# Two-layer model trunk with sparse paged attention and a state-space scan

A Trainium2 kernel in Tile, and a series of changes to it. Each change is traced through the code, then its result is given.

The kernel carries 544 token columns through an attention layer and a state-space layer, holding the residual as sixteen tiles of 128 by 544 values. `linear` streams weight blocks, splits each into an `F32R` high and low part, and accumulates three matmuls per step and column half in PSUM before an `evac` callback takes the block out. `weave` advances generators of side work, such as the parameter ops, the index scores and the scan, between groups of those matmuls. The state-space layer passes its matrices, states and outputs through the DRAM tiles `dT`, `dhs` and `dy`, which DMAs write and later load. The framework records every access to a tile, orders dependent instructions and DMAs with semaphores, and hands out pool slots as earlier tiles are released.

## The inputs

The reference program's inputs, by name, type and shape:

~~~text
x_prompt: float32 [1, 512, 2048]
x_sample: float32 [8, 4, 2048]
cache_k: float32 [1, 160, 128, 4, 128]
cache_v: float32 [1, 160, 128, 4, 128]
cache_kidx: float32 [1, 160, 128, 64]
state_ssm_re: float32 [1, 8, 128, 64]
state_ssm_im: float32 [1, 8, 128, 64]
page_table: int32 [8, 16]
p_prompt: float32 [2, 1, 512, 256]
p_sample: float32 [2, 8, 4, 256]
norm_w: float32 [2, 2048]
final_norm_w: float32 [2048]
rel_bias: float32 [32, 16]
attn_w_in: float32 [1, 2048, 6224]
attn_w_out: float32 [1, 2048, 2048]
ssm_w_in: float32 [1, 2048, 4096]
ssm_lambda_re: float32 [1, 128, 64]
ssm_lambda_im: float32 [1, 128, 64]
ssm_log_dt: float32 [1, 128]
ssm_b_re: float32 [1, 128, 64, 16]
ssm_b_im: float32 [1, 128, 64, 16]
ssm_c_re: float32 [1, 128, 16, 64]
ssm_c_im: float32 [1, 128, 16, 64]
ssm_d: float32 [1, 2048]
ssm_w_glu: float32 [1, 2048, 2048]
ssm_b_glu: float32 [1, 2048]
ssm_w_out: float32 [1, 2048, 2048]
ple_norm_w: float32 [2, 2048]
ple_w_gate: float32 [2, 2048, 2048]
ple_w_proj: float32 [2, 256, 2048]
~~~

## The kernel

This version passes the check below. Parts that the changes do not touch are left out, as marked.

~~~python
import math
from contextlib import ExitStack, nullcontext
import numpy as np
import concourse.bass as bass
import concourse.tile as tile
from concourse import mybir
from concourse.bass import IndirectOffsetOnAxis, ds
from concourse._compat import with_exitstack
F32 = mybir.dt.float32
F32R = mybir.dt.float32r
BF16 = mybir.dt.bfloat16
I32 = mybir.dt.int32
AF = mybir.ActivationFunctionType
ALU = mybir.AluOpType
AX = mybir.AxisListType
PSUM = bass.MemoryType.PSUM
P = 128
D = 2048
KB = 16
SEQ = 512
NB = 8
TS = 4
T = 544
HT = 272
PAST = 2048
NPOOL = 160
NPG = 16
TOPK_P = 128
TOPK_S = 256
EPS = 1e-6
BIG = 1e30
INADM = -3.0e38
FILL = -3.2e38
MARK = -3.4e38
QSC = 128 ** -0.5
LS = PAST + 32
W = 192
def _lay_cols(a):
    k, n = a.shape
    return np.ascontiguousarray(a.reshape(k // P, P, n // P, P).transpose(2, 1, 0, 3))
def _perm1():
    order = []
    for kr in range(8):
        k = 7 - kr
        if k < 4:
            order += [SEQ + 4 * b + k for b in range(NB)]
        order += [8 * c + k for c in range(64)]
    return np.array(order)
# ... lines 49 to 87 left out
def lay_inputs(i):
# ... lines 89 to 101 left out
    cols = lambda a: a.reshape(-1, KB, P).transpose(2, 1, 0)
    out["nw"] = np.concatenate([cols(f("norm_w")), cols(f("ple_norm_w")), cols(f("final_norm_w")),
                                cols(f("ssm_b_glu"))], axis=2)
    out["rb"] = f("rel_bias")
# ... lines 106 to 115 left out
    out["wu"] = _lay_cols(wu)
    out["wg1"] = _lay_cols(ws[:, 2048:])
    out["wglu"] = _lay_cols(f("ssm_w_glu")[0])
    out["wo1"] = _lay_cols(f("ssm_w_out")[0])
# ... lines 120 to 142 left out
OUT_SHAPES = [(KB, P, T), (4, P, T), (4, P, T), (64, T), (2, P, 64), (2, P, 64, NB)]
# ... lines 144 to 158 left out
def trunk(ctx: ExitStack, tc: tile.TileContext, a: dict, outs: list, upto: int = 99, dbg: dict = None):
    nc = tc.nc
    pe, act, dve, pool, sp = nc.tensor, nc.scalar, nc.vector, nc.gpsimd, nc.sync
    o_y, o_k, o_v, o_ki, o_sp, o_ss = outs
    dbg = dbg or {}
    def opn(st, name, bufs=1, side="left"):
        return st.enter_context(tc.tile_pool(name=name, bufs=bufs, side=side, reuse_waits="tile"))
    const = opn(ctx, "const")
    wp = opn(ctx, "wp", 3)
    xpool, tpool = [None], [None]
    plin = ctx.enter_context(tc.tile_pool(name="plin", bufs=2, space=PSUM))
    pps = ctx.enter_context(tc.tile_pool(name="pps", bufs=4, space=PSUM))
    def bank(name):
        return pps.tile([P, 512], F32, name=name, tag="ps")
    def lin2(name):
        return plin.tile([P, 2, 512], F32, name=name, tag="lin")
    def mm(out, lhsT, rhs, start, stop):
        pe.matmul(out, lhsT=lhsT, rhs=rhs, start=start, stop=stop)
    ca = const.tile([P, CA_N], F32, name="ca")
    sp.dma_start(ca, a["c_a"])
    ident = ca[:, CA_ID:CA_ID + P]
    nw = const.tile([P, KB, 6], F32, name="nw")
    sp.dma_start(nw, a["nw"])
    rstd = const.tile([P, T], F32, name="rstd")
    def halves(t):
        return t.rearrange("p (c n) -> p c n", c=2)
    rstd2 = halves(rstd)
    def new_x(pl=None):
        return ((pl or xpool[0]).tile([P, T], F32R, name="xh", tag="xh"),
                (pl or xpool[0]).tile([P, T], F32R, name="xl", tag="xl"))
    def split(x, src, wcol=None):
        xh, xl = x
        if wcol is None:
            act.activation(xh, src, AF.Copy)
            dve.tensor_tensor(xl, src, xh.bitcast(F32), op=ALU.subtract)
        else:
            act.activation(xh, src, AF.Copy, scale=wcol)
            dve.scalar_tensor_tensor(xl, src, wcol, xh.bitcast(F32), op0=ALU.mult, op1=ALU.subtract)
        return x
    def make_x(src, wcol=None, pl=None):
        return split(new_x(pl), src, wcol)
    lo_eng = [dve]
    def load_w(src, shape):
        n = shape[0] * shape[1]
        raw = wp.tile([P, 1024], F32, name="wraw", tag="wraw", bufs=2)
        hi = wp.tile([P, 1024], F32R, name="whi", tag="whi")
        lo = wp.tile([P, 1024], F32R, name="wlo", tag="wlo")
        sp.dma_start(raw[:, :n].rearrange("p (k m) -> p k m", k=shape[0]), src)
        act.activation(hi[:, :n], raw[:, :n], AF.Copy)
        lo_eng[0].tensor_tensor(lo[:, :n], raw[:, :n], hi[:, :n].bitcast(F32), op=ALU.subtract)
        return (hi[:, :n].rearrange("p (k m) -> p k m", k=shape[0]),
                lo[:, :n].rearrange("p (k m) -> p k m", k=shape[0]))
    def mm3(outs2, wh, wl, x, first, last):
        xh, xl = x
        for n, (w_, x_) in enumerate(((wh, xh), (wh, xl), (wl, xh))):
            for c in range(2):
                mm(outs2[c], w_, x_[:, c * HT:(c + 1) * HT], first and n == 0, last and n == 2)
    def linear(wsrc, X, nblk, evac, M=P, first=None):
        for m in range(nblk):
            ps = lin2("lin")
            for hf in range(2):
                wh, wl = first[hf] if first and m == 0 else load_w(wsrc(m, hf), (8, M))
                for k in range(8):
                    kk = hf * 8 + k
                    mm3([ps[:M, c, :HT] for c in range(2)], wh[:, k, :], wl[:, k, :], X[kk], kk == 0, kk == 15)
                    if kk == 15:
                        evac(m, ps[:M, :, :HT])
                    if kk % 4 == 3:
                        yield
    def wblk(w):
        return lambda m, hf: w[m][:, hf * 8:(hf + 1) * 8, :]
    def weave(main, side, rate, drain=True):
        due = 0.0
        for i, _ in enumerate(main):
            due += rate(i) / 4 if callable(rate) else rate / 4
            while due >= 1.0:
                next(side, None)
                due -= 1.0
        if drain:
            for _ in side:
                pass
    def run(gen):
        for _ in gen:
            pass
    def chain(*gens):
        for g in gens:
            yield from g
    def tmp(name):
        return tpool[0].tile([P, T], F32, name=name, tag="t")
    class Norm:
        def __init__(self, *accs):
            self.accs = accs
            self.seen = set()
        def add(self, src, which=0):
            acc, eng = self.accs[which], (dve, pool)[which]
            if which not in self.seen:
                self.seen.add(which)
                act.activation(acc, src, AF.Square)
            else:
                sq = tmp("sq")
                act.activation(sq, src, AF.Square)
                eng.tensor_tensor(acc, acc, sq, op=ALU.add)
        def rstd(self, out):
            var = self.accs[0]
            t = tmp("nr")
            for c in range(2):
                cc = slice(c * HT, (c + 1) * HT)
                ps = bank("nps")
                for i, acc in enumerate(self.accs):
                    mm(ps[:, :HT], ca[:, CA_ONE:CA_ONE + P], acc[:, cc], i == 0, i == len(self.accs) - 1)
                dve.tensor_scalar(var[:, cc], ps[:, :HT], EPS, None, op0=ALU.add)
                act.activation(out[:, cc], var[:, cc], AF.Sqrt)
                dve.reciprocal(out[:, cc], out[:, cc])
                dve.tensor_tensor(t[:, cc], out[:, cc], out[:, cc], op=ALU.mult)
                dve.tensor_tensor(t[:, cc], t[:, cc], var[:, cc], op=ALU.mult)
                dve.tensor_scalar(t[:, cc], t[:, cc], -0.5, 1.5, op0=ALU.mult, op1=ALU.add)
                dve.tensor_tensor(out[:, cc], out[:, cc], t[:, cc], op=ALU.mult)
            return out
    l0 = ctx.enter_context(ExitStack())
    up = opn(l0, "up", 17)
    def unit(name):
        return up.tile([P, T], F32, name=name, tag="u")
    dsg = tc.dram_tile([KB, P, T], F32, name="dsg")
    dh1 = tc.dram_tile([KB, P, T], F32, name="dh1")
    attn = l0.enter_context(ExitStack())
    ac = opn(attn, "ac")
    xs = ctx.enter_context(ExitStack())
    xpool[0] = opn(xs, "xp", 16, "right")
    qpad = ac.tile([P, NB, 4, 32], F32, name="qpad")
    pool.memset(qpad, 0.0)
    st0 = attn.enter_context(ExitStack())
    tpool[0] = opn(st0, "tu", 3)
    upq = opn(st0, "upq", 8)
    ac2 = opn(st0, "ac2")
    nst = st0.enter_context(ExitStack())
    n0p = opn(nst, "n0p")
    wki = lambda m, hf: a["wki"][:, hf * 8:(hf + 1) * 8, :]
    first = [load_w(wki(0, hf), (8, 80)) for hf in range(2)]
    n0 = Norm(*[n0p.tile([P, T], F32, name=f"nacc{i}") for i in range(2)])
    X = []
    for k in range(KB):
        xu = unit("xin")
        (sp if k % 2 else act).dma_start(xu, a["x"][k])
        X.append(make_x(xu, nw[:, k, 0:1]))
        n0.add(xu, int(k % 3 == 2))
    n0.rstd(rstd)
    nst.close()
    negid = ac.tile([P, P], BF16, name="negid")
    dve.tensor_scalar(negid, ident, BIG, None, op0=ALU.mult)
    nsel = [ac.tile([P, 128 * (tt + 1)], BF16, name=f"nsel{tt}") for tt in range(4)]
    expd = ac.tile([P, 4, P], BF16, name="expd")
    zb = ac.tile([P, P], BF16, name="zb")
    pool.memset(zb, 0.0)
    nsel_s = ac.tile([P, 544], BF16, name="nsel_s")
    pti = ac.tile([P, NB * NPG], I32, name="pti")
    sp.dma_start(pti, bass.AP(tensor=a["pt"].tensor, offset=a["pt"].offset, ap=[[0, P], [1, NB * NPG]]))
    idk = ac.tile([P, NB * NPG], I32, name="idk")
    dve.tensor_scalar(idk, pti, 128.0, ca[:, CA_ROW:CA_ROW + 1], op0=ALU.mult, op1=ALU.add)
    idi = ac.tile([P, 4, NPG], I32, name="idi")
# ... lines 318 to 322 left out
    HS = P * 384
    kw = tmp("kw")
    kz = [ac2.tile([P, T], F32, name=f"kz{i}") for i in range(2)]
    cb = ac2.tile([P, CB_OH], F32, name="cb")
    sp.dma_start(cb, a["c_b"][:, :CB_OH])
    dT = tc.dram_tile([P, P, P], F32, name="dT")
    z16 = ac2.tile([16, 112], F32, name="z16")
    pool.memset(z16, 0.0)
    def tables():
        cbb = tmp("cbb")
# ... lines 333 to 335 left out
        sp.dma_start(cbb[:, :512], a["c_b"][:, CB_OH:CB_EX])
        dve.tensor_copy(nsel[0], cbb[:, 384:512])
        rb = ac2.tile([32, 16], F32, name="rb")
        sp.dma_start(rb, a["rb"])
        vps = bank("vps")
        mm(vps[:16, :384], rb, cbb[:32, :384], True, True)
        vec = tmp("vec")
        act.copy(vec[:16, :384], vps[:16, :384])
        sp.dma_start(dvec, vec[:16, None, :384].to_broadcast([16, P, 384]))
    pool.memset(kz[0][64:128], 0.0)
    pool.memset(kz[1][0:64], 0.0)
    def evac_ki(m, ps):
        dve.tensor_tensor(halves(kw[:80]), ps, rstd2[:80], op=ALU.mult)
        act.copy(kz[0][0:64], kw[0:64])
        pool.dma_start(kz[1][64:128], kw[0:64])
        pool.dma_start(o_ki, kw[0:64])
    run(linear(wki, X, 1, evac_ki, M=80, first=first))
    tables()
    qi = [upq.tile([P, T], F32, name=f"qi{m}", tag="qi") for m in range(8)]
    def evac_qi(m, ps):
        dve.tensor_tensor(halves(qi[m]), ps, rstd2, op=ALU.mult)
    prm = st0.enter_context(ExitStack())
    pq = opn(prm, "pq")
    ops = []
    cnt = [0]
    def pt_(name=None):
        cnt[0] += 1
        return pq.tile([P, W], F32, name=f"pq{cnt[0]}" if name is None else name)
    def tt(o, x, y, op):
        ops.append(lambda: dve.tensor_tensor(o, x, y, op=op))
        return o
    def tsc(o, x, s1, s2, op0, op1=None):
        if op1 is None:
            ops.append(lambda: dve.tensor_scalar(o, x, s1, None, op0=op0))
        else:
            ops.append(lambda: dve.tensor_scalar(o, x, s1, s2, op0=op0, op1=op1))
        return o
    MAGIC = 12582912.0
    M_, A_, S_ = ALU.mult, ALU.add, ALU.subtract
    ni = pq.tile([P, W], I32, name="ni")
    def horner(o, x, cs):
        tsc(o, x, cs[0], cs[1], M_, A_)
        for c in cs[2:]:
            tt(o, o, x, M_)
            tsc(o, o, c, None, A_)
        return o
    tn, tr, tq = pt_(), pt_(), pt_()
    def expf(o, x):
        tsc(o, x, -87.0, 88.0, ALU.max, ALU.min)
        tsc(tn, o, 1.0 / math.log(2.0), MAGIC, M_, A_)
        tsc(tn, tn, MAGIC, None, S_)
        tsc(tr, tn, -0.693359375, None, M_)
        tt(tr, tr, o, A_)
        tsc(tq, tn, 2.12194440e-4, None, M_)
        tt(tr, tr, tq, A_)
        horner(o, tr, [1.0 / math.factorial(n) for n in range(8, -1, -1)])
        tsc(tn, tn, 127.0, 8388608.0, A_, M_)
        ops.append(lambda: dve.tensor_copy(ni, tn))
        return tt(o, o, ni.bitcast(F32), M_)
    lam = pq.tile([P, 3, W], F32, name="lam")
# ... lines 396 to 420 left out
    rec = pq.tile([P, 16, 240], F32, name="rec")
# ... lines 422 to 434 left out
    tt(den, den, tq, A_)
    ops.append(lambda: dve.reciprocal(den, den))
    tsc(am1, ar, -1.0, None, A_)
    cov = lambda r: rec[:, :, 216 + 12 * r:228 + 12 * r]
# ... lines 439 to 449 left out
    def powers():
        t3, a3, b3 = v12(tq), v12(ar), v12(ai)
        for n in range(2, 9):
            pr_, pi_, wr, wi = pwv(0, n - 1), pwv(1, n - 1), pwv(0, n), pwv(1, n)
            dve.tensor_tensor(wr, pr_, a3, op=M_)
            dve.tensor_tensor(t3, pi_, b3, op=M_)
            dve.tensor_tensor(wr, wr, t3, op=S_)
            yield
            dve.tensor_tensor(wi, pr_, b3, op=M_)
            dve.tensor_tensor(t3, pi_, a3, op=M_)
            dve.tensor_tensor(wi, wi, t3, op=A_)
            if n in (4, 8):
                e3 = pq.tile([P, 3, 16, 4], F32, name=f"e3_{n}")
                dve.tensor_copy(e3[:, 0], wr[:, :, :4])
                dve.tensor_scalar(e3[:, 1], wi[:, :, :4], -1.0, None, op0=M_)
                dve.tensor_copy(e3[:, 2], wi[:, :, :4])
                pool.dma_start(dpa[n // 4 - 1], e3.rearrange("p r m k -> p r (m k)"))
            yield
        r9 = lambda r: rec[:, :, 108 * r:108 * r + 108].rearrange("p m (n w) -> p m n w", w=12)[:, :, :, 4:]
        dve.tensor_scalar(cov(1)[:, :, 4:], cov(1)[:, :, 4:], sg, None, op0=M_)
        dve.tensor_scalar(r9(0), r9(0), nsg, None, op0=M_)
        dve.tensor_scalar(r9(1), r9(1), -1.0, None, op0=M_)
        pool.dma_start(drec.rearrange("m p c -> p m c"), rec)
    def zero_fill(kr):
        n = (7 - kr) * 16
        sp.dma_start(bass.AP(tensor=dT.tensor, offset=dT.offset + kr * 2048, ap=[[P, 16], [P * P, P], [1, n]]),
                     z16[:, None, :n].to_broadcast([16, P, n]))
    def param_ops():
        for i, op in enumerate(ops):
            op()
            if i % 14 == 13 and i < 98:
                zero_fill(i // 14)
            yield
        yield from powers()
    params = param_ops()
    weave(linear(wblk(a["wqi"]), X, 8, evac_qi), params, 24)
    prm.close()
    ip = opn(st0, "ip")
    ip2 = opn(st0, "ip2", 2)
    def prompt_scores():
        wtok, sc = [], []
        for tt in range(1, 4):
            wps = bank("wps")
            pe.transpose(wps[:, :80], kw[:80, tt * P:(tt + 1) * P], ident[:80, :80])
            w_ = ip.tile([P, 16], F32, name=f"wtok{tt}")
            act.activation(w_, wps[:, 64:80], AF.Copy, scale=1.0 / 32)
            wtok.append(w_)
        def scores(tt):
            S = P * (tt + 1)
            s = ip2.tile([P, 512], F32, name="sc")[:, :S]
            sc.append(s)
            for h in range(16):
                qps = bank("qps")
                mm(qps[:, :S], qi[h // 2][:, tt * P:(tt + 1) * P], kz[h % 2][:, :S], True, True)
                rl = ip2.tile([P, 512], F32, name="rl")
                act.activation(rl[:, :S], qps[:, :S], AF.Relu)
                wcol = wtok[tt - 1][:, h:h + 1]
                if h == 0:
                    dve.tensor_scalar(s[:, :S - P], rl[:, :S - P], wcol, None, op0=ALU.mult)
                    dve.scalar_tensor_tensor(s[:, S - P:], rl[:, S - P:S], wcol, cb[:, CB_M0:CB_M0 + P],
                                             op0=ALU.mult, op1=ALU.add)
                else:
                    dve.scalar_tensor_tensor(s, rl[:, :S], wcol, s, op0=ALU.mult, op1=ALU.add)
                if h % 2:
                    yield
        def select(tt):
            s = sc[tt - 1]
            for r in range(TOPK_P // 8):
                m8 = ip2.tile([P, 8], F32, name="m8")
                dve.max(m8, s)
                dve.match_replace(s, m8, s, MARK)
                if r % 2:
                    yield
            dve.tensor_scalar(nsel[tt], s, MARK, None, op0=ALU.is_gt)
        yield from chain(scores(1), scores(2), select(1), scores(3), select(2), select(3))
    def sample_scores():
        qbd = ip.tile([P, 4, P], F32, name="qbd")
        pool.memset(qbd, 0.0)
        qis = ip2.tile([P, 512], F32, name="rl")[:, :256].rearrange("p (m c) -> p m c", m=8)
# ... lines 529 to 542 left out
        wbf = ip.tile([P, 160], F32, name="wbd")
        pool.memset(wbf, 0.0)
        dve.scalar_tensor_tensor(wbf.rearrange("p (a b) -> p a b", a=4)[:, :, :8],
                                 wps[:, :32].rearrange("p (a b) -> p a b", a=4), 1.0 / 32,
                                 cb[:, None, CB_WM:CB_WM + 8].to_broadcast([P, 4, 8]), op0=ALU.mult, op1=ALU.mult)
        kn = ip.tile([P, 32], F32, name="kn")
        pool.tensor_tensor(kn, kz[0][:, SEQ:T], kz[1][:, SEQ:T], op=ALU.add)
        ssc = ip.tile([P, 544], F32, name="ssc")
# ... lines 551 to 553 left out
        for c in range(5):
            n = 512 if c < 4 else 32
            if c == 4:
                act.copy(ssc[:, :512], acc)
                acc = bank("sacc")
            rows = slice(32 * min(c, 3), 32 * min(c, 3) + 32)
            for pr in range(4):
                if c < 4:
                    kt = ip2.tile([P, 544], F32, name="kit", bufs=3)
                    for j in range(4):
                        pool.indirect_dma_start(kt[:, j * P:(j + 1) * P], None, a["cki"],
                                                IndirectOffsetOnAxis(ap=idi[:, pr, 4 * c + j:4 * c + j + 1], axis=0))
                else:
                    kt = kn
                qps = bank("sqps")
                mm(qps[:, :n], qbd[:, pr, :], kt[:, :n], True, True)
                rl = ip2.tile([P, 512], F32, name="rl")
# ... lines 571 to 574 left out
        wk = ip.tile([P, 544], F32, name="wk")
        lst = ip.tile([P, 256], F32, name="lst")
        src = ssc
        for r in range(32):
            m8 = lst[:, 8 * r:8 * r + 8]
            dve.max(m8, src)
            if r < 31:
                dve.match_replace(wk, m8, src, MARK)
            src = wk
            if r % 4 == 3:
                yield
        two = lambda tag: [ip2.tile([P, 512], F32, name=tag)[:32].rearrange("p (l k) -> p l k", l=2) for _ in range(2)]
# ... lines 587 to 598 left out
        tr = ip.tile([32, 2], F32, name="tr")
# ... lines 600 to 603 left out
        trb = ip.tile([P, 2], F32, name="trb")
# ... lines 605 to 607 left out
        eq, cum = wk, ip2.tile([P, 544], F32, name="kit", bufs=3)
# ... lines 609 to 618 left out
    for g in range(4):
        for b2 in range(2):
            row = 32 * g + 16 * b2
            sp.dma_start(
                bass.AP(tensor=dbs.tensor, offset=dbs.offset + row * 160, ap=[[4 * 160, 4], [160, 4], [1, 128]]),
                bass.AP(tensor=dvec.tensor, offset=dvec.offset + 4 * g * HS + 127, ap=[[383, 4], [HS, 4], [1, 128]]))
            for t in range(4):
                sp.dma_start(
                    bass.AP(tensor=dbs.tensor, offset=dbs.offset + (row + 4 * t) * 160 + 128,
                            ap=[[160, 4], [4, 8], [1, 4]]),
                    bass.AP(tensor=dvec.tensor, offset=dvec.offset + 4 * g * HS + 255 - t,
                            ap=[[HS, 4], [0, 8], [1, 4]]))
    q = []
    def evac_q(h, ps):
        q.append(unit(f"q{h}"))
        dve.scalar_tensor_tensor(halves(q[h]), ps, -QSC, rstd2, op0=ALU.mult, op1=ALU.mult)
        g, r = h // 4, h % 4
        src = q[h][:, SEQ:T].rearrange("p (b e t) -> p e b t", e=2, t=4)
        dst = qpad.rearrange("p (b e) g (f t r) -> p e f g r b t", e=2, f=2, t=4)
        for e in range(2):
            pool.tensor_copy(dst[:, e, e, g, r], src[:, e])
    def idx():
        ps_, ss_ = prompt_scores(), sample_scores()
        for i, _ in enumerate(ps_):
            if i % 2:
                next(ss_)
            yield
        yield from ss_
# ... lines 647 to 650 left out
    vtok = sgo.tile([P, 4, 512], F32, name="vtok")
    vnew = sgo.tile([32, 512], F32, name="vnew")
    kT = [sgo.tile([P, T], F32, name=f"kT{g}") for g in range(4)]
    sgs = sgo.tile([P, KB, 32], F32, name="sgs")
    osamp = sgo.tile([P, KB, 32], F32, name="osamp")
    bS = sgo.tile([P, 256], F32, name="bS")
    bN = sgo.tile([P, 32], F32, name="bN")
# ... lines 658 to 662 left out
    def evac_k(m, ps):
        dve.tensor_tensor(halves(kT[m]), ps, rstd2, op=ALU.mult)
        sp.dma_start(o_k[m], kT[m])
    def evac_v(m, ps):
        v = tmp("v")
        dve.tensor_tensor(halves(v), ps, rstd2, op=ALU.mult)
        sp.dma_start(o_v[m], v)
        tp = bank("vtp")
        for tt in range(4):
            pe.transpose(tp[:, tt * P:(tt + 1) * P], v[:, tt * P:(tt + 1) * P], ident)
        act.copy(vtok[:, :, m * P:(m + 1) * P], tp.rearrange("p (a b) -> p a b", a=4))
        tp = bank("vtp")
        pe.transpose(tp[:32, :P], v[:, SEQ:T], ident)
        act.copy(vnew[:, m * P:(m + 1) * P], tp[:32, :P])
    def evac_gate(m, ps):
        g = tmp("g")
        dve.scalar_tensor_tensor(halves(g), ps, 0.5, rstd2, op0=ALU.mult, op1=ALU.mult)
        th = tmp("th")
        act.activation(th, g, AF.Tanh)
        dve.scalar_tensor_tensor(g, th, 1.0, g, op0=ALU.add, op1=ALU.mult)
        sp.dma_start(dsg[m], g)
        pool.tensor_copy(sgs[:, m, :], g[:, SEQ:T])
    paged = []
    def load_page(src, b, j, dst):
        col = b * NPG + j
        if j % 2 == 0:
            pool.indirect_dma_start(dst, None, src, IndirectOffsetOnAxis(ap=idk[:, col:col + 1], axis=0))
            return
        cm = tc.issue_after(paged[-8].ins) if len(paged) >= 8 else nullcontext()
        with cm:
            pg = sp.value_load(pti[0:1, col:col + 1], min_val=0, max_val=NPOOL - 1)
        paged.append(sp.dma_start(dst, src.rearrange("(n p) e -> n p e", p=P)[ds(pg, 1)].rearrange("o p e -> (o p) e")))
    def load_chunk(src, pr, c, name):
        tiles = []
        for b2 in range(2):
            t = kv(name)
            for j in range(2):
                load_page(src, 2 * pr + b2, 2 * c + j, t[:, j, :])
            tiles.append(t)
        return tiles
    def kv(name):
        return ap_.tile([P, 2, 512], F32, name=name, tag="kv", bufs=4)
    def pair(pr):
        L = ap_.tile([P, LS], F32, name="L", bufs=1)
        mx = ap_.tile([P, 8], F32, name="mx")
# ... lines 708 to 740 left out
        for c in range(10):
            if c < 9:
                n = 2 if c < 8 else 1
                tp = bank("stp")
                pt_ = ap_.tile([P, 2, P], F32, name="pt")
# ... lines 746 to 769 left out
        for b2 in range(2):
            ot = ap_.tile([P, 2, P], F32, name="pt")[:, 0]
# ... lines 772 to 784 left out
    bias = [hp.tile([P, 512], F32, name=f"bias{i}", bufs=1) for i in range(3)]
    for b in bias:
        pool.memset(b[:, :256], 0.0)
    def head(h):
# ... lines 789 to 792 left out
        sg = hp.tile([P, SEQ], F32, name="sg")
        sp.dma_start(sg, dsg[h][:, :SEQ])
        pT = hp.tile([P, 4, 512], F32, name="pT")
        st = hp.tile([P, 3, 4], F32, name="st")
        prs = []
        for tt in range(4):
            S = P * (tt + 1)
# ... lines 800 to 804 left out
            pr_ = hp.tile([P, 512], F32, name="pr", bufs=8)
# ... lines 806 to 813 left out
        for tt in range(4):
            S = P * (tt + 1)
# ... lines 816 to 840 left out
    XO = [make_x(q[h]) for h in range(16)]
# ... lines 842 to 846 left out
    sd = pc.tile([P, 32], F32, name="sd")
# ... lines 848 to 851 left out
    def m_first(m):
        rc = pw.tile([P, 240], F32, name="rc")
# ... lines 854 to 857 left out
        b1 = pw.tile([P, 2, 4, 16], F32, name="b1")
        sp.dma_start(b1, a["b1"][:, :, g4])
        b2 = pw.tile([P, 2, 8, 16], F32, name="b2")
        sp.dma_start(b2, a["b2"][:, :, g8])
        c2 = pw.tile([P, 2, 8, 16], F32, name="c2")
        sp.dma_start(c2, a["c2"][:, :, g8])
        bb = pw.tile([P, 2, 4, 16], F32, name="bb")
        tb = pw.tile([P, 4, 16], F32, name="tb", bufs=1)
# ... lines 866 to 872 left out
        mt = pw.tile([P, 2, 4, P], F32, name="mt")
        tm = pw.tile([P, 4, P], F32, name="tm_", bufs=1)
# ... lines 875 to 887 left out
        b8 = pw.tile([P, 9, 16], F32, name="b8")
        t8 = pw.tile([P, 8, 16], F32, name="t8", bufs=1)
# ... lines 890 to 894 left out
        cat_ = pw.tile([P, 8, 9, 16], F32, name="cat")
        tct = pw.tile([P, 9, 16], F32, name="tct")
# ... lines 897 to 903 left out
    def m_second(m, mt, b8, cat_):
        sp.dma_start(dca[m], cat_[:, :, 1:9, :].rearrange("p g k j -> p g (k j)"))
        mo = pw.tile([P, 2, 4, P], F32, name="mo", bufs=1)
# ... lines 907 to 913 left out
        if m % 8 == 0:
            kall[0] = pc.tile([P, 16, P], F32, name="kall")
# ... lines 916 to 927 left out
        if m % 8 == 7:
            for i in range(4):
                for kr in range(8):
                    n = (kr + 1) * 16
                    off = (64 * (m // 8) + i) * P * P + kr * 2048 + (7 - kr) * 16
                    sp.dma_start(bass.AP(tensor=dT.tensor, offset=dT.offset + off,
                                         ap=[[P, 16], [4 * P * P, 16], [1, n]]),
                                 ka[32 * i:32 * i + 16, :, :n])
        yield
    def ssm_matrices():
        prev = iter(())
        for m in range(17):
            cur = m_first(m) if m < 16 else iter((None, None))
            next(cur)
            yield
            next(prev, None)
            yield
            res = next(cur)
            yield
            next(prev, None)
            yield
            prev = m_second(m, *res) if m < 16 else None
    n1 = Norm(tmp("nacc"))
    h1 = []
    def evac_o(m, ps):
        xu = unit("xr")
        sp.dma_start(xu, a["x"][m])
        dve.tensor_tensor(halves(xu), ps, halves(xu), op=ALU.add)
        n1.add(xu)
        h1.append(xu)
    matrices = ssm_matrices()
    weave(linear(wblk(a["wo"]), XO, 16, evac_o, first=wo_first), matrices, 2.1, drain=False)
    if "h1" in dbg:
        for m in range(16):
# ... lines 962 to 964 left out
    def ple(l, hin, ncol, emit, side=iter(())):
        nm = emit["norm"]
        Xh = [make_x(hin[k], nw[:, k, ncol:ncol + 1]) for k in range(KB)]
        pxs = ctx.enter_context(ExitStack())
        pxp = opn(pxs, "pxp", 2)
        px = []
        for k in range(2):
            pu = tmp("pu")
            sp.dma_start(pu, a["p"][l, k])
            px.append(make_x(pu, pl=pxp))
        r2 = halves(nm.rstd(tmp("rstd")))
        proj = [None]
        def evac(m, ps):
            if m % 4 == 0:
                proj[0] = load_w(a["wpp"][l, m // 4], (2, 512))
            wh, wl = proj[0]
            cs = slice((m % 4) * P, (m % 4 + 1) * P)
            pps_ = [bank("pp") for _ in range(2)]
            for k in range(2):
                mm3([t[:, :HT] for t in pps_], wh[:, k, cs], wl[:, k, cs], px[k], k == 0, k == 1)
            g = tmp("pg")
            dve.scalar_tensor_tensor(halves(g), ps, 0.5, r2, op0=ALU.mult, op1=ALU.mult)
            act.activation(g, g, AF.Tanh)
            for c in range(2):
                cc = slice(c * HT, (c + 1) * HT)
                dve.scalar_tensor_tensor(g[:, cc], g[:, cc], 1.0, pps_[c][:, :HT], op0=ALU.add, op1=ALU.mult)
            emit["out"](m, g, hin[m])
        weave(linear(wblk(a["wpg"][l]), Xh, 16, evac), side, 2.3)
        pxs.close()
    n2 = Norm(tmp("nacc"))
# ... lines 995 to 1016 left out
    X = [make_x(h2[k], nw[:, k, 1:2]) for k in range(KB)]
# ... lines 1018 to 1020 left out
    l0.close()
    sc_ = opn(ss, "sc")
    tpool[0] = opn(ss, "tu3", 4)
    sw = opn(ss, "sw", 2)
    Hh = [sc_.tile([P, 2, 32, 73], F32, name=f"Hb{i}") for i in range(2)]
    h0c = sc_.tile([P, 2, 64, NB], F32, name="h0c")
    Sh = [sc_.tile([P, 2, 32, NB], F32, name=f"Ss{i}") for i in range(2)]
# ... lines 1028 to 1031 left out
    A4, A8 = sc_.tile([P, 3, 64], F32, name="A4"), sc_.tile([P, 3, 64], F32, name="A8")
# ... lines 1033 to 1035 left out
    zt = sc_.tile([P, KB, 8], F32, name="zt")
    pool.memset(zt, 0.0)
    for kr in range(8):
        off = kr * 10240 + (72 if kr >= 4 else 0)
        sp.dma_start(bass.AP(tensor=dus.tensor, offset=dus.offset + off, ap=[[80, P], [P * 640, KB], [1, 8]]), zt)
    def evac_u(m, ps):
        u = tmp("u")
        dve.tensor_tensor(halves(u), ps, rstd2, op=ALU.mult)
        base = dus.offset + m * P * 640
        dst = lambda off, kr0, n: bass.AP(tensor=dus.tensor, offset=base + kr0 * 10240 + off,
                                          ap=[[80, P], [10240, 4], [1, n]])
        lo = u[:, 0:256].rearrange("p (k c) -> p k c", k=4)
        hi = u[:, 256:544].rearrange("p (k c) -> p k c", k=4)
# ... lines 1049 to 1051 left out
        uR = sw.tile([P, 8, 80], F32, name="uR")
        sp.dma_start(uR, dus[m])
        mi = sw.tile([P, 2, 4, P], F32, name="mi")
# ... lines 1055 to 1066 left out
    def scan(i):
        Hb, Ss = Hh[i], Sh[i]
        gs = slice(32 * i, 32 * i + 32)
        for c in range(9, 72):
            t1 = sw.tile([P, 2, 32], F32, name="t1")
            t2 = sw.tile([P, 2, 32], F32, name="t2")
            dve.tensor_tensor(t1, A8[:, 0:1, gs].to_broadcast([P, 2, 32]), Hb[:, :, :, c], op=ALU.mult)
            dve.tensor_tensor(t2, A8[:, 1:3, gs], Hb[:, ::-1, :, c], op=ALU.mult)
            dve.tensor_tensor(t1, t1, t2, op=ALU.add)
            dve.tensor_tensor(Hb[:, :, :, c + 1], Hb[:, :, :, c + 1], t1, op=ALU.add)
            yield
        for ri in range(2):
            for e in range(2):
                sp.dma_start(bass.AP(tensor=dhs.tensor, offset=dhs.offset + (64 * i + e) * P * 72 + ri * 64 * 72,
                                     ap=[[72, 64], [2 * P * 72, 32], [1, 72]]),
                             Hb[64 * e:64 * e + 64, ri, :, 0:72])
        fin = sc_.tile([P, 2, 32], F32, name=f"fin{i}")
        dve.tensor_copy(fin, Hb[:, :, :, 72])
        sp.dma_start(o_sp.rearrange("r p g -> p r g")[:, :, gs], fin)
        for ri in range(2):
            t1 = tmp("st1")[:, :256].rearrange("p (g b) -> p g b", b=NB)
            dve.tensor_tensor(t1, A4[:, 0, gs, None].to_broadcast([P, 32, NB]), h0c[:, ri, gs], op=ALU.mult)
            dve.tensor_tensor(Ss[:, ri], Ss[:, ri], t1, op=ALU.add)
            dve.tensor_tensor(t1, A4[:, 1 + ri, gs, None].to_broadcast([P, 32, NB]), h0c[:, 1 - ri, gs], op=ALU.mult)
            dve.tensor_tensor(Ss[:, ri], Ss[:, ri], t1, op=ALU.add)
        sp.dma_start(o_ss.rearrange("r p g b -> p r g b")[:, :, gs].rearrange("p r g b -> p r (g b)"),
                     Ss.rearrange("p r g b -> p r (g b)"))
        yield
    scan0, scan1 = scan(0), scan(1)
    weave(linear(wblk(a["wu"]), X, 16, evac_u), scan0, lambda i: 8 if i >= 31 else 0, drain=False)
    dy = tc.dram_tile([KB, P, T], F32, name="dy")
    def y_first(m):
        uR = sw.tile([P, 8, 80], F32, name="uR")
        sp.dma_start(uR, dus[m])
        hR = sw.tile([P, 8, 72], F32, name="hR")
        sp.dma_start(hR, dhs[8 * m:8 * m + 8].rearrange("g p c -> p g c"))
        tm = sw.tile([P, 8, P], F32, name="tm")
        sp.dma_start(tm, dT[8 * m:8 * m + 8].rearrange("g p c -> p g c"))
        cm = sw.tile([P, 8, P], F32, name="cm")
        sp.dma_start(cm, dca[m])
        yield
        yt = sw.tile([72, 8, P], F32, name="yt")
        for hf in range(2):
            yb = bank("yb")
            for gi in range(4):
                g = 4 * hf + gi
                mm(yb[:72, gi * P:(gi + 1) * P], uR[:, g, 0:72], tm[:, g, :], True, False)
                mm(yb[:72, gi * P:(gi + 1) * P], hR[:, g, :], cm[:, g, :], False, True)
            act.copy(yt.rearrange("p k (g j) -> p g k j", g=8)[:, 4 * hf:4 * hf + 4],
                     yb[:72, :].rearrange("p (g k j) -> p g k j", g=4, k=8))
            yield yt
    def y_second(m, yt):
        yu = tmp("yu")
        for part in range(2):
            tb = bank("ytp")
            for i in range(4):
                k = 7 - (4 * part + i)
                pe.transpose(tb[:, i * 72:(i + 1) * 72], yt[:, k, :], ident[:72, :72])
            tv = tb[:, :288].rearrange("p (k c) -> p k c", k=4)
            if part == 0:
                act.copy(yu[:, 0:256].rearrange("p (k c) -> p k c", k=4), tv[:, :, 8:])
            else:
                act.copy(yu[:, 256:544].rearrange("p (k c) -> p k c", k=4), tv)
        t = tmp("yg")
        act.activation(t, yu, AF.Square)
        dve.tensor_scalar(t, t, 0.044715, 1.0, op0=ALU.mult, op1=ALU.add)
        dve.tensor_tensor(t, t, yu, op=ALU.mult)
        act.activation(t, t, AF.Tanh, scale=math.sqrt(2.0 / math.pi))
        dve.scalar_tensor_tensor(yu, t, 1.0, yu, op0=ALU.add, op1=ALU.mult)
        sp.dma_start(dy[m], yu)
    def outputs():
        run(scan0)
        yt = None
        nxt = y_first(0)
        next(nxt)
        for m in range(16):
            cur = nxt
            if m == 7:
                run(scan1)
            if m < 15:
                nxt = y_first(m + 1)
                next(nxt)
            for hf in range(2):
                yt_ = next(cur)
                for _ in range(5):
                    next(scan1, None)
                yield
            if yt is not None:
                y_second(m - 1, yt)
            yt = yt_
            yield
        y_second(15, yt)
    def evac_g1(m, ps):
        g = tmp("g")
        dve.scalar_tensor_tensor(halves(g), ps, 0.5, rstd2, op0=ALU.mult, op1=ALU.mult)
        th = tmp("th")
        act.activation(th, g, AF.Tanh)
        dve.scalar_tensor_tensor(g, th, 1.0, g, op0=ALU.add, op1=ALU.mult)
        sp.dma_start(dsg[m], g)
    weave(linear(wblk(a["wg1"]), X, 16, evac_g1), outputs(), 3.5)
    ss.close()
    l1 = ctx.enter_context(ExitStack())
    up = opn(l1, "up1", 17)
    tpool[0] = opn(l1, "tu4", 8)
    XY = []
    for k in range(KB):
        yu = tmp("yl")
        sp.dma_start(yu, dy[k])
        XY.append(make_x(yu))
    bh = const.tile([P, KB], F32, name="bh")
    dve.tensor_scalar(bh, nw[:, :, 5], 0.5, None, op0=ALU.mult)
    z = []
    def evac_glu(m, ps):
        sg = tmp("sgl")
        sp.dma_start(sg, dsg[m])
        yu = tmp("yl")
        sp.dma_start(yu, dy[m])
        u = unit("z")
        act.activation(halves(u), ps, AF.Tanh, bias=bh[:, m:m + 1], scale=0.25)
        dve.scalar_tensor_tensor(u, u, 1.0, yu, op0=ALU.add, op1=ALU.mult)
        dve.scalar_tensor_tensor(u, u, 0.25, sg, op0=ALU.mult, op1=ALU.mult)
        z.append(u)
    run(linear(wblk(a["wglu"]), XY, 16, evac_glu))
    XZ = [make_x(z[k]) for k in range(KB)]
    n3 = Norm(tmp("nacc"))
    h3 = []
    def evac_o1(m, ps):
        hu = unit("h3")
        sp.dma_start(hu, dh1[m])
        dve.tensor_tensor(halves(hu), ps, halves(hu), op=ALU.add)
        n3.add(hu)
        h3.append(hu)
    run(linear(wblk(a["wo1"]), XZ, 16, evac_o1))
    n4 = Norm(tmp("nacc"))
    h4 = []
    def out1(m, g, h):
        dve.scalar_tensor_tensor(h, g, 0.5, h, op0=ALU.mult, op1=ALU.add)
        n4.add(h)
        h4.append(h)
    ple(1, h3, 3, {"norm": n3, "out": out1})
    rf = n4.rstd(tmp("rstd"))
    for m in range(16):
        dve.scalar_tensor_tensor(h4[m], h4[m], nw[:, m, 4:5], rf, op0=ALU.mult, op1=ALU.mult)
        sp.dma_start(o_y[m], h4[m])
def kernel(**inputs):
    import concourse.bacc as _bacc
    from concourse.bass_utils import run_bass_kernel_spmd as _run
    nc = _bacc.Bacc("TRN2", target_bir_lowering=False, num_devices=1)
    arrays, args = {}, {}
    for name, v in lay_inputs(inputs).items():
        arrays[f"in_{name}_dram"] = v
        args[name] = nc.dram_tensor(f"in_{name}_dram", v.shape, mybir.dt.from_np(v.dtype), kind="ExternalInput").ap()
    outs = [nc.dram_tensor(f"out_{i}_dram", s, F32, kind="ExternalOutput").ap() for i, s in enumerate(OUT_SHAPES)]
    with tile.TileContext(nc, schedule_with_timeline_sim=True) as tc:
        trunk(tc, args, outs)
    r = _run(nc, [arrays], core_ids=[0])
    return unlay_outputs([np.asarray(r.results[0][f"out_{i}_dram"]) for i in range(len(OUT_SHAPES))])
~~~

## The check

Each version is built for the chip and then run in the instruction-level simulator with its race detector on. The run must end, and the outputs must be finite and agree with the reference within bounds. A version can fail by a data race (a PSUM bank conflict among them), a semaphore race, a deadlock, NaN or inf, wrong values, a read of memory that it has not written, or a refusal by the build. The simulator fills memory that was never written with NaN and refuses most reads of bytes that still belong to an earlier tile. Tile gives a tile its slot at its first write; tiles of one tag take their slots in the order in which the code first writes them, while other ready work may be reordered; a deadlock over slots is found when the kernel is built.

## Change 1, to the kernel above

~~~diff
--- before.py
+++ after.py
@@ -470,15 +470,9 @@
         dve.tensor_scalar(r9(0), r9(0), nsg, None, op0=M_)
         dve.tensor_scalar(r9(1), r9(1), -1.0, None, op0=M_)
         pool.dma_start(drec.rearrange("m p c -> p m c"), rec)
-    def zero_fill(kr):
-        n = (7 - kr) * 16
-        sp.dma_start(bass.AP(tensor=dT.tensor, offset=dT.offset + kr * 2048, ap=[[P, 16], [P * P, P], [1, n]]),
-                     z16[:, None, :n].to_broadcast([16, P, n]))
     def param_ops():
-        for i, op in enumerate(ops):
+        for op in ops:
             op()
-            if i % 14 == 13 and i < 98:
-                zero_fill(i // 14)
             yield
         yield from powers()
     params = param_ops()
~~~

The change deletes `zero_fill` and its calls in `param_ops`, so the loop over `ops` now only issues each op and yields. Two things are to be checked: whether every element of `dT` that `y_first` loads into `tm` is written by some remaining DMA, and whether `param_ops` still issues all of `ops` and `powers()` before `prm.close()`.

`dT` holds 128 groups of 128 rows by 128 columns, and `y_first` loads eight whole groups into `tm`. The stores in `m_second` use `kr * 2048 + (7 - kr) * 16` in `off` and `n = (kr + 1) * 16`, so in rows 16·kr to 16·kr+15 they write columns 16·(7−kr) to 127. The deleted DMA started at `kr * 2048` with `n = (7 - kr) * 16`, which is columns 0 to 16·(7−kr)−1 of the same rows, exactly the complement. Without it 256·(7+6+5+4+3+2+1) = 7,168 of the 16,384 elements of every group stay unwritten.

`param_ops` still calls `op()` for each entry of `ops` and then runs `yield from powers()`. `weave(linear(wblk(a["wqi"]), X, 8, evac_qi), params, 24)` keeps `drain=True` and exhausts the generator before `prm.close()`, so this place holds.

The first load, from `y_first(0)`, reads groups 0 to 7 with those columns included. The simulator filled them with NaN. A chip would multiply arbitrary bytes there instead of zeros.

Verdict: it produces NaN or inf.

Result: the version produced NaN or inf.

~~~text
NonfiniteError: dT_298 has 57344 nan elements, 43.75%
~~~

## Change 2, to the kernel above

~~~diff
--- before.py
+++ after.py
@@ -1166,8 +1166,8 @@
     weave(linear(wblk(a["wg1"]), X, 16, evac_g1), outputs(), 3.5)
     ss.close()
     l1 = ctx.enter_context(ExitStack())
+    tpool[0] = opn(l1, "tu4", 8)
     up = opn(l1, "up1", 17)
-    tpool[0] = opn(l1, "tu4", 8)
     XY = []
     for k in range(KB):
         yu = tmp("yl")
@@ -1202,12 +1202,13 @@
     def out1(m, g, h):
         dve.scalar_tensor_tensor(h, g, 0.5, h, op0=ALU.mult, op1=ALU.add)
         n4.add(h)
+        act.activation(h, h, AF.Copy, scale=nw[:, m, 4:5])
         h4.append(h)
     ple(1, h3, 3, {"norm": n3, "out": out1})
     rf = n4.rstd(tmp("rstd"))
     for m in range(16):
-        dve.scalar_tensor_tensor(h4[m], h4[m], nw[:, m, 4:5], rf, op0=ALU.mult, op1=ALU.mult)
-        sp.dma_start(o_y[m], h4[m])
+        (pool if m % 4 == 3 else dve).tensor_tensor(h4[m], h4[m], rf, op=ALU.mult)
+        (act if m % 2 else sp).dma_start(o_y[m], h4[m])
 def kernel(**inputs):
     import concourse.bacc as _bacc
     from concourse.bass_utils import run_bass_kernel_spmd as _run
~~~

The change opens `tu4` before `up1`, moves the final norm weight into an in-place scaling in `out1`, and spreads the last multiplies and stores over more engines. Two things are to be checked: whether `n4.add(h)` reads `h` before the scaling overwrites it, and whether `tu4` and `up1`, in their new order, write only bytes that earlier tiles have released.

`Norm.add` issues `act.activation(acc, src, AF.Square)` for the first block and `act.activation(sq, src, AF.Square)` for the other fifteen, and each reads `h`. The new `act.activation(h, h, AF.Copy, scale=nw[:, m, 4:5])` follows in program order and writes the same tile, so the recorded write-after-read edge keeps it behind the square. The variance is therefore that of the unscaled `h`. `ple` built every `Xh` from `hin[k]` before its first `evac`, and the result is still (h·nw)·rf.

Both pools enter `l1` after `ss.close()`. They hold 8 and 17 slots of 544·4 = 2,176 bytes, 54,400 bytes in either order, and both live until `l1` ends. A slot's first write waits for the release of the tiles that held its bytes, wherever the pool begins, and `tpool[0]` is set before the first `tmp("yl")`.

The multiplies on `pool` read only the SBUF tiles `h4[m]` and `rf`, so the bar on GpSimd access to PSUM does not apply. Each store to `o_y[m]` waits for its multiply, whichever queue issues it.

Verdict: it passes the check.

Result: the version passed the check.

## Change 3, to the kernel above

~~~diff
--- before.py
+++ after.py
@@ -342,6 +342,10 @@
         vec = tmp("vec")
         act.copy(vec[:16, :384], vps[:16, :384])
         sp.dma_start(dvec, vec[:16, None, :384].to_broadcast([16, P, 384]))
+        for kr in range(7):
+            n = (7 - kr) * 16
+            sp.dma_start(bass.AP(tensor=dT.tensor, offset=dT.offset + kr * 2048, ap=[[P, 16], [P * P, P], [1, n]]),
+                         z16[:, None, :n].to_broadcast([16, P, n]))
     pool.memset(kz[0][64:128], 0.0)
     pool.memset(kz[1][0:64], 0.0)
     def evac_ki(m, ps):
~~~

The change adds to `tables()` a loop that writes zeros from `z16` into seven row groups of `dT`, while the `zero_fill` calls in `param_ops` remain. Two things are to be checked: whether `z16` holds its zeros before the added DMAs read it, and whether the repeated writes to `dT` are ordered against each other and against the stores in `m_second`.

`pool.memset(z16, 0.0)` stands right after the allocation of `z16`, and `tables()` is called only after `run(linear(wki, X, 1, evac_ki, M=80, first=first))`. The tile is `[16, 112]`, and the added sources take `n` columns from 112 at `kr` = 0 down to 16 at `kr` = 6, so every read stays inside zeroed bytes. The read-after-write edge on `z16` makes the SP queue wait for the memset.

An added fill writes columns 0 to 16·(7−kr)−1 of rows 16·kr to 16·kr+15 in all 128 groups. `zero_fill(kr)` names the same bytes with the same zeros. The Trainium skill's page "DMA: Bandwidth & Descriptors" says that one queue does not order two DMAs and only the completion semaphore does; the framework sets that wait for the overlap on `dT`.

The stores in `m_second` start at column `(7 - kr) * 16` with `n = (kr + 1) * 16`, so they cover columns 16·(7−kr) to 127 and share no element with a fill. `y_first` loads `dT` after both sets and waits for them, so it reads complete groups.

Verdict: it passes the check.

Result: the version passed the check.

## Change 4, on top of change 3

~~~diff
--- before.py
+++ after.py
@@ -474,15 +474,9 @@
         dve.tensor_scalar(r9(0), r9(0), nsg, None, op0=M_)
         dve.tensor_scalar(r9(1), r9(1), -1.0, None, op0=M_)
         pool.dma_start(drec.rearrange("m p c -> p m c"), rec)
-    def zero_fill(kr):
-        n = (7 - kr) * 16
-        sp.dma_start(bass.AP(tensor=dT.tensor, offset=dT.offset + kr * 2048, ap=[[P, 16], [P * P, P], [1, n]]),
-                     z16[:, None, :n].to_broadcast([16, P, n]))
     def param_ops():
-        for i, op in enumerate(ops):
+        for op in ops:
             op()
-            if i % 14 == 13 and i < 98:
-                zero_fill(i // 14)
             yield
         yield from powers()
     params = param_ops()
@@ -1099,7 +1093,7 @@
     scan0, scan1 = scan(0), scan(1)
     weave(linear(wblk(a["wu"]), X, 16, evac_u), scan0, lambda i: 8 if i >= 31 else 0, drain=False)
     dy = tc.dram_tile([KB, P, T], F32, name="dy")
-    def y_first(m):
+    def outputs(m):
         uR = sw.tile([P, 8, 80], F32, name="uR")
         sp.dma_start(uR, dus[m])
         hR = sw.tile([P, 8, 72], F32, name="hR")
@@ -1118,8 +1112,6 @@
                 mm(yb[:72, gi * P:(gi + 1) * P], hR[:, g, :], cm[:, g, :], False, True)
             act.copy(yt.rearrange("p k (g j) -> p g k j", g=8)[:, 4 * hf:4 * hf + 4],
                      yb[:72, :].rearrange("p (g k j) -> p g k j", g=4, k=8))
-            yield yt
-    def y_second(m, yt):
         yu = tmp("yu")
         for part in range(2):
             tb = bank("ytp")
@@ -1138,28 +1130,6 @@
         act.activation(t, t, AF.Tanh, scale=math.sqrt(2.0 / math.pi))
         dve.scalar_tensor_tensor(yu, t, 1.0, yu, op0=ALU.add, op1=ALU.mult)
         sp.dma_start(dy[m], yu)
-    def outputs():
-        run(scan0)
-        yt = None
-        nxt = y_first(0)
-        next(nxt)
-        for m in range(16):
-            cur = nxt
-            if m == 7:
-                run(scan1)
-            if m < 15:
-                nxt = y_first(m + 1)
-                next(nxt)
-            for hf in range(2):
-                yt_ = next(cur)
-                for _ in range(5):
-                    next(scan1, None)
-                yield
-            if yt is not None:
-                y_second(m - 1, yt)
-            yt = yt_
-            yield
-        y_second(15, yt)
     def evac_g1(m, ps):
         g = tmp("g")
         dve.scalar_tensor_tensor(halves(g), ps, 0.5, rstd2, op0=ALU.mult, op1=ALU.mult)
@@ -1167,7 +1137,19 @@
         act.activation(th, g, AF.Tanh)
         dve.scalar_tensor_tensor(g, th, 1.0, g, op0=ALU.add, op1=ALU.mult)
         sp.dma_start(dsg[m], g)
-    weave(linear(wblk(a["wg1"]), X, 16, evac_g1), outputs(), 3.5)
+    for i, _ in enumerate(linear(wblk(a["wg1"]), X, 16, evac_g1)):
+        if i % 4 != 3:
+            continue
+        i //= 4
+        for _ in range(8):
+            next(scan0, None) if i == 0 else next(scan1, None)
+        if i == 0:
+            run(scan0)
+            for _ in range(8):
+                next(scan1, None)
+        if i >= 9:
+            run(scan1)
+        outputs(i)
     ss.close()
     l1 = ctx.enter_context(ExitStack())
     up = opn(l1, "up1", 17)
~~~

The change drops `zero_fill`, merges `y_first` and `y_second` into `outputs(m)`, and replaces the last `weave` with a loop that advances the scans and calls `outputs(i)` after each `wg1` block. Two things are to be checked: whether `scan1` has stored its part of `dhs` before `outputs` loads it, and whether each `outputs(i)` call executes its body through the store to `dy[m]`.

`linear` yields four times per block, so the new loop body runs for `i` = 0 to 15. `scan` yields 63 times in `for c in range(9, 72)`, and its 64th advance issues the stores to `dhs`. The `wu` weave already gives `scan0` 66 advances, two at each index from 31 to 63, so the stores of groups 0 to 63 are issued before the loop. Block 0 advances `scan1` eight times; blocks 1 to 7 add 56 advances, so block 7 issues the stores of groups 64 to 127. The load `dhs[8 * m:8 * m + 8]` first names group 64 at `m` = 8, so this place holds.

The merged `outputs(m)` still contains the bare `yield` after `sp.dma_start(cm, dca[m])`. That makes it a generator function, so the statement `outputs(i)` only creates a generator object and executes none of its body. The loop discards the object without a `next` or `run`. In all sixteen blocks the loads, the matmuls and `sp.dma_start(dy[m], yu)` are never issued.

After `ss.close()` the `XY` loop starts with `sp.dma_start(yu, dy[k])` at `k` = 0. Every element of `dy[0]` is unwritten memory, which the simulator filled with NaN.

Verdict: it produces NaN or inf.

Result: the version produced NaN or inf.

~~~text
NonfiniteError: dy_19352 has 69632 nan elements, 100%
~~~
